# A change to a kernel

A Trainium2 kernel in raw Bass. Each change is traced through the code before it is run; then its result is given, and at the end why.

## The inputs

From the reference program:

~~~python
D_MODEL = 2048
BATCH = 1
SEQ = 256
DEPTH = 1
CTX_LEN = 256
GRID_W = 64
MIX_WIDTH = D_MODEL
MLSTM_HEAD_DIM = 128
MLSTM_HEADS = (MIX_WIDTH // 2) // MLSTM_HEAD_DIM
MLSTM_WIDTH = MLSTM_HEADS * MLSTM_HEAD_DIM
MLSTM_CHUNK = 128
DIFF_V_DIM = 128
DIFF_QK_DIM = DIFF_V_DIM // 2
DIFF_HEADS = (MIX_WIDTH - MLSTM_WIDTH) // DIFF_V_DIM
DIFF_WIDTH = DIFF_HEADS * DIFF_V_DIM
ROPE_FREQS = DIFF_QK_DIM // 4
ROPE_BASE = 10000.0
Q_BLOCK = 128
D_FF = 5632
CONV_W = 3
N_MOD = 6
EPS = 1e-6
OFF_MQ = 0
OFF_MK = MLSTM_WIDTH
OFF_MV = 2 * MLSTM_WIDTH
OFF_MO = 3 * MLSTM_WIDTH
OFF_MG = 4 * MLSTM_WIDTH
OFF_DQ = OFF_MG + 4 * MLSTM_HEADS
OFF_DK = OFF_DQ + DIFF_HEADS * 2 * DIFF_QK_DIM
OFF_DV = OFF_DK + DIFF_HEADS * 2 * DIFF_QK_DIM
IN_COLS = OFF_DV + DIFF_WIDTH
DEPTH_2 = 2
ROPE_THETA = 10000.0
GQA_HEADS = 8
GQA_KV_HEADS = 2
GQA_GROUP = GQA_HEADS // GQA_KV_HEADS
GQA_HEAD_DIM = 128
GQA_WIDTH = GQA_HEADS * GQA_HEAD_DIM
MLA_HEADS = 8
MLA_NOPE_DIM = 128
MLA_ROPE_DIM = 64
def setup_inputs(seed=0):
    out = dict(first_inputs(seed))
    for name, value in second_inputs(seed + 1).items():
        if name != "x":
            out[name + "_2"] = value
    return out
def setup_inputs(seed=0):
    import zlib
    import numpy as np
    out = dict(_drawn_inputs(seed))
    spreads = {}
    factors = {'g_pre_mix': 4.003,
     'g_post_mix': 3.4,
     'conv_qk_b': 8.0,
     'g_mlstm': 6.493,
     'lambda_q1': 8.0,
     'lambda_k1': 2.952,
     'lambda_q2': 2.944,
     'g_diff': 4.935,
     'g_pre_ffn': 2.818,
     'g_post_ffn': 3.78,
     'conv_ffn_b': 7.447,
     'ctx_2': 4.299,
     'b_ada_2': 8.0,
     'norm_g_2': 8.0,
     'q_gain_2': 8.0,
     'k_gain_2': 8.0,
     'cq_gain_2': 8.0,
     'ckv_gain_2': 8.0,
     'w_uq_2': 3.735,
     'final_g_2': 2.911}
    for name, (base, spread) in spreads.items():
        noise = np.random.default_rng([zlib.crc32(name.encode()), seed]).standard_normal(out[name].shape)
        drawn = base * np.exp(spread * noise) if base else spread * noise
        out[name] = __import__('jax').numpy.asarray(drawn.astype(out[name].dtype))
    for name, factor in factors.items():
        out[name] = (out[name] * factor).astype(out[name].dtype)
    return out
~~~

## The kernel

This version passes the check below. Parts that the changes do not touch are left out, as marked.

~~~python
import math
from contextlib import ExitStack
import numpy as np
import concourse.bass as bass
from concourse import mybir
F32 = mybir.dt.float32
F32R = mybir.dt.float32r
I32 = mybir.dt.int32
ACT = mybir.ActivationFunctionType
ALU = mybir.AluOpType
AX_X = mybir.AxisListType.X
P = 128
D = 2048
KT = D // P
LAT_TILES = (0, 1)
# ... lines 16 to 20 left out
D_FF = 5632
FF_TILES = D_FF // P
# ... lines 23 to 36 left out
TURN_AFTER = 2
LEAD = 4
LAM_INIT = 0.8 - 0.6 * math.exp(-0.0)
C_IDENT, C_TRIU, C_TRIL = 0, 128, 256
# ... lines 41 to 66 left out
        for at, n in ((C_GROPE, 32), (C_MROPE, 16)):
# ... lines 68 to 76 left out
    def __init__(self, kind, w, ktiles, col, width, tiles, lhs, act, dve, pe=None, pool=None, store=None):
        self.kind, self.w, self.ktiles, self.col, self.width = kind, w, ktiles, col, width
        self.tiles, self.lhs = tiles, lhs
        self.act, self.dve, self.pe, self.pool, self.store = act, dve, pe, pool, store
        self.n_units = ktiles if kind == "F" else (ktiles + UNIT_K - 1) // UNIT_K
# ... lines 82 to 84 left out
        self.both, self.fma, self.prefill = 0, None, None
# ... lines 86 to 89 left out
        self.bank = 0
        self.number = None
        self.leave_after = LEAVE_AFTER
        self.leave_units = None
        self.later = []
# ... lines 95 to 101 left out
def leave_step(steps, at, g):
    if g.leave_units is None:
        return min(at + g.leave_after, len(steps))
    mains = [i for i, (m, _) in enumerate(steps) if i > at and m.kind != "F"]
    return mains[g.leave_units] if g.leave_units < len(mains) else len(steps)
class Phase:
    def __init__(self, steps, side, first, then, hooks):
        self.steps = steps
        self.hooks = hooks
# ... lines 111 to 123 left out
        for at, (g, j) in enumerate(steps):
            if j == g.n_units - 1:
                turn = g.turn_at if g.kind == "F" else min(at + TURN_AFTER, end)
# ... lines 127 to 138 left out
def build(nc, A):
    ctx = ExitStack()
    with ctx:
        def sem(name):
            return ctx.enter_context(nc.semaphore(name))
        BASE = 16512
        KB = 1024
        S0 = BASE
        R0 = S0 + 14144
        H0 = R0 + 64 * KB
        W0 = H0 + 64 * KB
        SPARE = W0 + 64 * KB
        def place(name, shape, at, dt=F32):
            return nc.alloc_sbuf_tensor_at(name, shape, dt, offset=at)
        bank = ctx.enter_context(nc.psum_tensor("bank", [P, 8 * 512], F32))
        banks = [bank[:, 512 * i:512 * i + 512] for i in range(8)]
        at = [S0]
# ... lines 156 to 170 left out
        ident = cst[:, C_IDENT:C_IDENT + P]
# ... lines 172 to 185 left out
        evac_act = sem("evac_act")
        evac_dve = sem("evac_dve")
# ... lines 188 to 217 left out
        dve_order = sem("dve_order")
# ... lines 219 to 224 left out
        conv_in = sem("conv_in")
        conv_out = sem("conv_out")
# ... lines 227 to 274 left out
        def chain(eng, who, ins):
            counts[who] += 1
            ins.then_inc(order[who], 1)
            eng.wait_ge(order[who], counts[who])
# ... lines 279 to 314 left out
        def gemms(mains, sums=(), lead=8, tail=3, rest=4, side=None, first=None, then=None, start=(), hooks=None, hosts=None, prev=(), fill=0, ready=None, late=None, needs=None):
# ... lines 316 to 365 left out
        def aux_dmas(eng, pairs):
            for dst, src in pairs:
                eng.dma_start(dst, src).then_inc(aux_landed, 16)
# ... lines 369 to 384 left out
        def head_norms(dve, parts, stats, scratch, after=None):
# ... lines 386 to 455 left out
        later = [
# ... lines 457 to 468 left out
        V_QKW, V_QKB, V_CQ, V_CKV, V_FFW, V_FFB = 128, 176, (192, 196), (200, 204), 256, 256 + 3 * 88
# ... lines 470 to 472 left out
        def s0_pe(e):
            e.wait_ge(c_landed, 16 * len(c_rows))
            e.transpose(banks[0][:, 0:128], vrows[:, 0, :], ident).then_inc(t_pe, 1)
        def s0_act_loads(e):
            for dst, src in c_rows:
                e.dma_start(dst, src).then_inc(c_landed, 16)
        def s0_act(e):
# ... lines 480 to 483 left out
            e.activation(c_wide[:, :, 0:2], sc_t[:, 0:32].rearrange("p (v k) -> p k v", v=2), ACT.Copy).then_inc(t_act, 1)
# ... lines 485 to 489 left out
        def vec_pe(e):
            e.wait_ge(aux_landed, 16 * len(later))
            for copied in norm_copy:
                e.wait_ge(copied, KT // 2)
            for i, (b, n, _) in enumerate(VB[1:]):
                e.transpose(banks[4 + i][:, 0:n], vrows[0:n, b, :], ident[0:n, 0:n]).then_inc(t_pe, 1)
# ... lines 496 to 512 left out
        def step(who, n=1):
# ... lines 514 to 516 left out
        def mod_groups(w, b, pair, vecs):
            out = []
            for q in range(D // 512):
                for blk, vec in vecs:
# ... lines 521 to 527 left out
                    def act(e, g, i=i):
                        if i >= 2:
                            e.wait_ge(mod_out, i - 1)
                        e.activation(mrow[i % 2][0:32 * MOD_COLS, :], banks[g.bank][0:32 * MOD_COLS, :], ACT.Copy).then_inc(row_ready, 1)
# ... lines 532 to 540 left out
                    def dve(e, g, i=i, vec=vec, q=q):
                        e.wait_ge(mod_out, i + 1)
                        turned = banks[g.bank + 1][:, :].rearrange("p (k r) -> p k r", r=P)
# ... lines 544 to 554 left out
        def sum_groups(w, b, pair, blk, vec=None, both=0, row=None, gain=None):
            out = []
            for half in range(D // FMA_W):
# ... lines 558 to 564 left out
                turned = max(acc_used[a] for a in mine)
# ... lines 566 to 570 left out
                def pool(e, mine=mine, turned=turned, zeroed=zeroed, col=col, row0=row0, half=half):
                    if turned:
                        e.wait_ge(sum_out, turned)
# ... lines 574 to 598 left out
                def pe(e, g, mine=mine):
                    e.wait_ge(fma_done, g.fmas[-1])
                    e.wait_ge(evac_act, g.banks_from.number + 1)
                    e.wait_ge(evac_dve, g.banks_from.number + 1)
                    if g.number:
                        e.wait_ge(sum_evac, g.number)
# ... lines 605 to 618 left out
                def dve(e, g, mine=mine, half=half, row0=row0):
                    e.wait_ge(sum_out, g.number + 1)
# ... lines 621 to 636 left out
                def store(e, g, mine=mine, half=half):
                    e.wait_ge(sum_evac, g.number + 1)
# ... lines 639 to 647 left out
        def gate_load(dst, row, n, need):
            def pool(e):
                e.wait_ge(rows_stored, 16 * need)
                for i in range(n):
                    e.dma_start(dst[:, i, :], gate_rows[row + i:row + i + 1, :].broadcast_to([P, D])).then_inc(gate_landed, 16)
# ... lines 653 to 660 left out
        def norm_join(group0, X, nt, z, tmp, hi, lo, gain, v_shift, v_scale, pre, late, spin):
# ... lines 662 to 664 left out
            segs = [(0, 2 * P, 0)] + ([(2 * P, 4 * P, 1)] if nt == 4 else [])
# ... lines 666 to 668 left out
                def dve(e):
                    if q >= 2:
                        e.wait_ge(norm_tr, kb + 2 * q - 2)
                    for t in range(nt):
                        last = e.tensor_scalar(z[:, q % 2, t, :], X[:, t, 2 * P * q:2 * P * q + 2 * P], tiny[:, 56 + t:57 + t], None, ALU.mult)
                    last.then_inc(norm_rows, 1)
                return dve
            def first_dve(e):
# ... lines 677 to 680 left out
                e.wait_ge(sum_evac, late.number + 1)
# ... lines 682 to 684 left out
            def spin_pe(e):
                before = group0.banks_from
                e.wait_ge(evac_act, before.number + 1)
                e.wait_ge(evac_dve, before.number + 1)
# ... lines 689 to 730 left out
            def hooks(steps):
                def parts(at):
# ... lines 733 to 736 left out
                    for q in range(KT // 2):
                        yield "pe", at(group0, max(q - 1, 0)), turn_pe(q)
                        later = 0 if q < 2 else at(group0, 7) + 1 if q == 7 else at(group0, q + 1)
# ... lines 740 to 748 left out
        def turn_piece(X, tiles, k, hi, lo, scale):
# ... lines 750 to 756 left out
            def act(e, bank):
                e.wait_ge(lat_tr, n)
                e.activation(hi[:, k, 0:w], bank[:, 0:w], ACT.Copy, scale=vecT[:, scale + k:scale + k + 1]).then_inc(lat_hi, 1)
            def dve(e, bank):
                e.wait_ge(lat_hi, n)
                e.scalar_tensor_tensor(lo[:, k, 0:w], bank[:, 0:w], vecT[:, scale + k:scale + k + 1],
                                       hi[:, k, 0:w].bitcast(F32), ALU.mult, ALU.subtract).then_inc(lat_lo, 1)
            return pe, act, dve
        def rows_piece(X, hi, lo):
# ... lines 766 to 771 left out
            def act(e, bank):
                e.wait_ge(lat_tr, n)
                e.activation(hi[:, :], bank[:, :], ACT.Copy).then_inc(lat_hi, 1)
            def dve(e, bank):
                e.wait_ge(lat_hi, n)
                e.tensor_tensor(lo[:, :], bank[:, :], hi[:, :].bitcast(F32), ALU.subtract).then_inc(lat_lo, 1)
            return pe, act, dve
        def turn_join(group0, X, tiles, hi, lo, order, held=0, more=None):
# ... lines 780 to 796 left out
            def hi_act(q):
                def act(e):
                    for i in (2 * q, 2 * q + 1):
                        e.wait_ge(cat_tr, base + i + 1)
                        e.activation(hi[:, 2 * order[q] + i % 2, 0:w], banks[b0 + i % 4][:, 0:w], ACT.Copy).then_inc(cat_hi_done, 1)
                return act
            def lo_dve(q):
                def dve(e):
                    for i in (2 * q, 2 * q + 1):
                        k = 2 * order[q] + i % 2
                        e.wait_ge(cat_hi_done, base + i + 1)
                        e.tensor_tensor(lo[:, k, 0:w], banks[b0 + i % 4][:, 0:w], hi[:, k, 0:w].bitcast(F32),
                                        ALU.subtract).then_inc(cat_lo_done, 1)
                return dve
            def hooks(steps):
                def parts(at):
                    for q in range(KT // 2):
                        yield "pe", at(group0, max(q - 2, 0)), turn_pe(q)
                        later = at(group0, 7) + 1 if q == 7 else at(group0, q + 1)
# ... lines 816 to 822 left out
            def turned(e):
                e.wait_ge(cat_tr, base + KT)
            return hooks, ready, turned
        def act_copies(dst, func=ACT.Copy):
            def act(e, g):
                for j, t in enumerate(g.tiles):
                    if j % 2 == 0:
                        last = e.activation(dst(t), banks[g.bank + j][:, 0:g.width], func)
                last.then_inc(evac_act, 1)
            return act
        def dve_copies(dst):
            def dve(e, g):
                for j, t in enumerate(g.tiles):
                    if j % 2 == 1:
                        last = e.tensor_copy(dst(t), banks[g.bank + j][:, 0:g.width])
                last.then_inc(evac_dve, 1)
            return dve
        def proj(w, ktiles, col, width, tiles, lhs, dst):
            return Group("A", w, ktiles, col, width, tiles, lhs, act_copies(dst), dve_copies(dst))
        def proj_act(w, ktiles, col, width, tiles, lhs, dst):
            def act(e, g):
                for j, t in enumerate(g.tiles):
                    last = e.activation(dst(t), banks[g.bank + j][:, 0:g.width], ACT.Copy)
                last.then_inc(evac_act, 1)
            def dve(e, g):
                e.sem_inc(evac_dve, 1)
            return Group("A", w, ktiles, col, width, tiles, lhs, act, dve)
        a_items, a_heads, a_kheads = [0], [0], [0]
        def attention(nheads, qtiles, key_tiles, comps, scale, q_of, k_of, v_of, out_of, bufs, group=1, pool=None, extra={}, ahead=0, probs_free=None):
# ... lines 852 to 865 left out
            if C == 2:
                q_bank, k_bank, scores_banks, turned, products = banks[7], banks[1], ((2, 3), (4, 5)), (0, 0), (6, 6)
            else:
                q_bank, k_bank, scores_banks, turned, products = banks[0], banks[1], ((2,), (3,)), (4, 5), (6, 7)
# ... lines 870 to 928 left out
            def act_kcopy(e, h):
# ... lines 930 to 932 left out
                e.activation(kT[:, kidx(h) % 2, 0:keys], k_bank[:, 0:keys], ACT.Copy).then_inc(a_kcopy, 1)
# ... lines 934 to 947 left out
            def act_trcopy(e, i):
# ... lines 949 to 952 left out
                e.activation(PT[:, i % 2, 0:keys], banks[turned[i % 2]][:, 0:keys], ACT.Copy).then_inc(a_trcopy, 1)
# ... lines 954 to 1011 left out
        def queries_nope_rope(nq, qn, qr_of, q_hi, q_lo, qr, k_hi, k_lo, kr_hi, kr_lo):
# ... lines 1013 to 1021 left out
            def act(e, h):
                if h >= 2:
                    e.wait_ge(a_scores, ib + (h - 1) * nq)
                e.activation(q_hi[:, h % 2, 0:w], qn[:, h, 0:w], ACT.Copy)
                e.wait_ge(a_prep, hb + h + 1)
                e.activation(qr[:, h % 2, 0:w], q_bank[:, 0:w], ACT.Copy).then_inc(a_qhi, 1)
            def dve(e, h):
                e.wait_ge(a_qhi, sb + h + 1)
                low = qr[64:128, h % 2, 0:w]
                e.tensor_tensor(low, q_bank[64:128, 0:w], low.bitcast(F32), ALU.subtract)
                e.tensor_tensor(q_lo[:, h % 2, 0:w], qn[:, h, 0:w], q_hi[:, h % 2, 0:w].bitcast(F32),
                                ALU.subtract).then_inc(a_qcopy, 1)
# ... lines 1034 to 1040 left out
        def queries_grouped(nq, q_of, k_of, scale, q_hi, q_lo, k_hi, k_lo, k_free):
# ... lines 1042 to 1058 left out
            def act(e, h):
                e.wait_ge(a_prep, hb + h + 1)
                if h % 4 == 0:
                    e.activation(k_hi[:, h // 4, :], k_bank[:, :], ACT.Copy).then_inc(a_khi, 1)
                if h >= 2:
                    e.wait_ge(a_scores, ib + (h - 1) * nq)
                e.activation(q_hi[:, h % 2, 0:w], q_bank[:, 0:w], ACT.Copy, scale=scale).then_inc(a_qhi, 1)
            def dve(e, h):
                if h % 4 == 0:
                    e.wait_ge(a_khi, khb + h // 4 + 1)
                    e.tensor_tensor(k_lo[:, h // 4, :], k_bank[:, :], k_hi[:, h // 4, :].bitcast(F32), ALU.subtract).then_inc(a_kcopy, 1)
                e.wait_ge(a_qhi, sb + h + 1)
                e.scalar_tensor_tensor(q_lo[:, h % 2, 0:w], q_bank[:, 0:w], scale, q_hi[:, h % 2, 0:w].bitcast(F32),
                                       ALU.mult, ALU.subtract).then_inc(a_qcopy, 1)
# ... lines 1073 to 1077 left out
        def layer_attention(qtiles, keys_of, queries, v_of, out_of, bufs, gates, gate_col, gates_out, extra={}, ahead=0, probs_free=None):
# ... lines 1079 to 1087 left out
            score_banks, turned, products = (2, 3), (4, 5), (6, 7)
# ... lines 1089 to 1104 left out
            def pe_scores(e, i):
                h, n = items[i]
                _, c, keys = span_of(i)
# ... lines 1108 to 1152 left out
            def act_trcopy(e, i):
# ... lines 1154 to 1157 left out
                e.activation(PT[:, i % 2, 0:keys], banks[turned[i % 2]][:, 0:keys], ACT.Copy).then_inc(a_trcopy, 1)
# ... lines 1159 to 1220 left out
        hT_hi = place("b1_hT_hi", [P, KT, TOK], H0, F32R)
        hT_lo = place("b1_hT_lo", [P, KT, TOK], H0 + 32 * KB, F32R)
        junk1 = place("b1_junk", [P, D], W0 + 32 * KB)
        tmp1 = place("b1_tmp", [P, 4, TOK], W0 + 40 * KB)
        xT = place("b1_xT", [P, KT, TOK], H0 + 32 * KB)
# ... lines 1226 to 1229 left out
        def start_squares(e):
            for t in range(4):
                start_square(e, t)
            e.sem_inc(norm_sq, 1)
# ... lines 1234 to 1237 left out
            def dve(e):
                e.tensor_scalar(x1[:, t, :], x1[:, t, :], tiny[:, 56 + t:57 + t], None, ALU.mult).then_inc(norm_x, 1)
            return dve
        XB = 6
        def start_turn(k0, k1):
            def pe(e):
                e.wait_ge(norm_x, 4)
                for k in range(k0, k1):
                    if k >= XB:
                        e.wait_ge(norm_copy[k % 2], (k - XB) // 2 + 1)
                    for t in range(4):
                        mm = e.transpose(banks[2 + k % XB][:, P * t:P * t + P], x1[:, t, P * k:P * k + P], ident)
                    mm.then_inc(norm_tr, 1)
            return pe
        def start_copy_act(k):
            def act(e):
                e.wait_ge(norm_tr, k + 1)
                e.activation(xT[:, k, :], banks[2 + k % XB][:, :], ACT.Copy).then_inc(norm_copy[0], 1)
            return act
        def start_copy_dve(k):
            def dve(e):
                e.wait_ge(norm_tr, k + 1)
                e.tensor_copy(xT[:, k, :], banks[2 + k % XB][:, :]).then_inc(norm_copy[1], 1)
            return dve
        def start_scales(q):
            def dve(e):
                sc = modv[:, 1, QK * q:QK * q + QK, :]
                g = vecT[:, V_GMIX + QK * q:V_GMIX + QK * q + QK].unsqueeze(2).broadcast_to([P, QK, 2])
                e.wait_ge(mod_evac_dve, 2 * q + 2)
                e.scalar_tensor_tensor(sc, sc, 1.0, g, ALU.add, ALU.mult).then_inc(norm_mod, 1)
            return dve
        def start_affine(k):
            def act(e):
# ... lines 1271 to 1274 left out
                for c in range(2):
                    s = slice(256 * c, 256 * c + 256)
                    last = e.activation(tmp1[:, k % 4, s], xT[:, k, s], ACT.Identity,
# ... lines 1278 to 1308 left out
        for q in range(2):
            gs.append(proj(w_in, KT, OFF_DQ + 512 * q, 512, LAT_TILES, lhs1,
# ... lines 1311 to 1319 left out
        def drope_dve(e):
            e.wait_ge(evac_act, dk_group.number + 1)
            e.wait_ge(evac_dve, dk_group.number + 1)
            for src in (o1[:, :, 1024:2048], dk[:, :, :]):
                for t in LAT_TILES:
# ... lines 1325 to 1330 left out
                    for half in range(2):
                        for ax in range(2):
                            chain(e, "dve", e.tensor_tensor(
                                r5[:, :, ax, half, :], x5[:, :, ax, 1 - half, :],
                                s4[:, ax, half, :].unsqueeze(1).broadcast_to([P, 16, 16]), ALU.mult))
# ... lines 1336 to 1341 left out
        whole = lambda g: [(g, j) for j in range(g.n_units)]
# ... lines 1343 to 1354 left out
        hooks = {"pe": {}, "act": {}, "dve": {}, "pool": {}}
        def hook(hooks, who, at, what):
            hooks[who].setdefault(at, []).append(what)
# ... lines 1358 to 1361 left out
        for at, k0, k1 in ((9, 0, 6), (12, 6, 12), (15, 12, 16)):
# ... lines 1363 to 1388 left out
        at = len(start) + 8
        hook(hooks, "act", at, vec_act)
        hook(hooks, "dve", at, lam_dve)
        hook(hooks, "pool", len(start) + 1, mods_out)
        for n, m in enumerate(mods):
            m.bank = 0
            m.banks_from = mods[n - 1] if n else None
        dq0.bank, dk0.bank = 2, 4
        for m in mods:
            m.plain = set(range(m.n_units))
        dq1.banks_from, dk1.banks_from = mods[-1], dk0
        gemms([dq1, dk1] + gs[4:6], sums_mix + sums_ffn[0:1], hosts=[(8, 7), (15, 8), (23, 8)], side=(dk_group, drope_dve, 1), then=rows_out, start=start, hooks=hooks, needs=needs)
        bufs1 = (place("b1_qT", [P, 2, 256], W0 + 48 * KB), place("b1_kT", [P, 2, TOK], W0 + 50 * KB),
                 place("b1_P", [P, 2, 2, TOK], W0 + 54 * KB), place("b1_PT", [P, 2, TOK], W0 + 62 * KB))
        attention(HEADS, LAT_TILES, ALL_TILES, 2, 64.0 ** -0.5,
                  lambda h, t: o1[:, t, 1024 + HD * h:1024 + HD * h + HD], lambda h, t: dk[:, t, HD * h:HD * h + HD],
                  lambda h, t: dv[:, t, HD * h:HD * h + HD],
                  lambda h, t: o1[:, t, 1024 + HD * h:1024 + HD * h + HD], bufs1)
        mq = place("b1_mq", [P, 8, 256], W0 + 16 * KB)
        mk = place("b1_mk", [P, 8, TOK], W0 + 24 * KB)
        mv = place("b1_mv", [P, 4, HEADS, HD + 1], W0 + 40 * KB)
# ... lines 1410 to 1430 stand in the diff
                                                           ALU.mult, ALU.add))
                    e.scalar_tensor_tensor(d[:, :, 0:255], u[:, :, 1:256],
                                           vecT[:, w_at + 2 * ntile_feat + f:w_at + 2 * ntile_feat + f + 1],
                                           d[:, :, 0:255], ALU.mult, ALU.add).then_inc(conv_out, 1)
            return n, act_part, dve_part
        def conv_group_qk(col, feat0, dst, tiles, kscale):
            ntok = P * len(tiles)
            n, ap, dp = conv_evac(None, V_QKW, V_QKB, 16, feat0, dst, ntok)
            n_conv[1] += 1
            def act(e, g):
                ap(e, g)
                e.wait_ge(conv_in, 4 * n + 4)
                e.sem_inc(evac_act, 1)
            def rest(e):
                dp(e, g, (2, 3))
                e.wait_ge(conv_out, 4 * n + 4)
                e.sem_inc(evac_dve, 1)
            def silu(js):
                def act(e):
                    e.wait_ge(conv_out, 4 * n + js.stop)
                    last = e.activation(dst[:, js, :], dst[:, js, :], ACT.Silu)
                    if kscale:
                        chain(e, "act", last)
                        last = e.activation(dst[:, js, :], dst[:, js, :], ACT.Copy, scale=HD ** -0.5)
                    last.then_inc(silu_out, 1) if js.stop == 4 else None
                return act
            g = Group("B", w_in, KT, col, 512, tiles, lhs1, act, lambda e, g: dp(e, g, (0, 1)))
            g.later = [("dve", 1, rest), ("act", 1, silu(slice(0, 2))), ("act", 2, silu(slice(2, 4)))]
            return g
        def mq_groups():
            return [conv_group_qk(512 * q, 4 * q, mq[:, 4 * q:4 * q + 4, :], LAT_TILES, False) for q in range(2)]
# ... lines 1462 to 1464 left out
        def gT_act(e, g):
            e.activation(gT[:, :], banks[g.bank][0:32, :], ACT.Copy).then_inc(evac_act, 1)
        def gT_dve(e, g):
            e.sem_inc(evac_dve, 1)
        mg = Group("B", w_in, KT, OFF_MG, 32, ALL_TILES, lhs1, gT_act, gT_dve)
        def mv_copy(q):
            def act(e, g):
                for j in (0, 2):
                    last = e.activation(mv[:, j, 4 * q:4 * q + 4, 0:HD],
                                        banks[g.bank + j][:, :].rearrange("p (h d) -> p h d", d=HD), ACT.Copy)
                last.then_inc(evac_act, 1)
            def dve(e, g):
                for j in (1, 3):
                    last = e.tensor_copy(mv[:, j, 4 * q:4 * q + 4, 0:HD],
                                         banks[g.bank + j][:, :].rearrange("p (h d) -> p h d", d=HD))
                last.then_inc(evac_dve, 1)
            return Group("A", w_in, KT, 2048 + 512 * q, 512, ALL_TILES, lhs1, act, dve)
        def act_only(dst, func):
            def act(e, g):
                for j, t in enumerate(g.tiles):
                    last = e.activation(dst(t), banks[g.bank + j][:, 0:g.width], func)
                last.then_inc(evac_act, 1)
            def dve(e, g):
                e.wait_ge(unit_used, g.units[-1] + 1)
                e.sem_inc(evac_dve, 1)
            return act, dve
        def mo_group(q):
            a, d_ = act_only(lambda t, q=q: mo[:, t, 512 * q:512 * q + 512], ACT.Sigmoid)
            return Group("A", w_in, KT, 3072 + 512 * q, 512, LAT_TILES, lhs1, a, d_)
# ... lines 1494 to 1502 left out
            def act(e):
                for h in range(HEADS):
                    last = e.activation(o1[:, 0, HD * h:HD * h + HD], o1[:, t, 1024 + HD * h:1024 + HD * h + HD], ACT.Square,
                                        accum_out=tiny[:, 8 * t + h:8 * t + h + 1])
                last.then_inc(diff_sq, 1)
                e.wait_ge(diff_sq, t + 1)
# ... lines 1509 to 1514 left out
            def dve(e):
                e.wait_ge(aux_landed, n_aux_gd)
                for h in range(h0, h0 + 4):
                    x = o1[:, t, 1024 + HD * h:1024 + HD * h + HD]
                    last = e.scalar_tensor_tensor(x, x, tiny[:, 16 + 8 * t + h:17 + 8 * t + h], gdb[:, :], ALU.mult, ALU.mult)
                chain(e, "dve", last)
# ... lines 1521 to 1535 left out
        onehot = place("b1_onehot", [HEADS, HEADS, P], H0)
        M_rows = place("b1_M_rows", [HEADS, 2, 2, P], H0 + 18 * KB)
        CH = [(2, 3, 0, 1), (3, 2, 1, 0)]
        EDGE = [P - 1, 0]
        gmb = place("b1_gmb", [P, 1024], H0 + 52 * KB)
        sq = place("b1_sq", [P, HD], H0 + 57 * KB)
# ... lines 1542 to 1545 left out
        def gates_turn_pe(e):
            e.wait_ge(evac_act, mg.number + 1)
            for t in range(4):
                mm = e.transpose(banks[1][:, 32 * t:32 * t + 32], gT[:, P * t:P * t + P], ident[0:32, 0:32])
# ... lines 1550 to 1562 left out
        def gates_rows_pe(e):
            e.wait_ge(t_dve, g_dve + 2)
            for d in range(2):
                for t in range(4):
                    e.matmul(banks[d][0:HEADS, P * t:P * t + P], la[:, 2 * t + d, :], tri[d], start=True, stop=True)
                    mm = e.transpose(banks[2 + d][0:HEADS, P * t:P * t + P], iv[:, 2 * t + d, :], ident)
# ... lines 1569 to 1581 left out
            def dve(e):
                e.tensor_tensor(f[:, :, sh:P], a_[:, :, sh:P], a_[:, :, 0:P - sh], ALU.max)
                e.tensor_copy(f[:, :, 0:sh], a_[:, :, 0:sh])
                e.tensor_tensor(b[:, :, 0:P - sh], b_[:, :, 0:P - sh], b_[:, :, sh:P], ALU.max)
                chain(e, "dve", e.tensor_copy(b[:, :, P - sh:P], b_[:, :, P - sh:P]))
# ... lines 1587 to 1654 left out
        def later_hooks(hooks, steps):
            mains = [(at, g, j) for at, (g, j) in enumerate(steps) if g.kind != "F"]
            for at, g, j in mains:
                if j == g.n_units - 1:
                    leave = min(at + LEAVE_AFTER, len(steps))
                    units = [at_ for at_, _, _ in mains if at_ > leave]
                    for who, behind, what in g.later:
                        hook(hooks, who, units[behind - 1] if behind <= len(units) else len(steps), what)
# ... lines 1663 to 1756 left out
        def m_act(e):
# ... lines 1758 to 1770 left out
            def b(i):
# ... lines 1772 to 1775 left out
                e.activation(Cn[:, i % 2, :, :], banks[3][:, 0:258].rearrange("p (c t) -> p c t", c=2),
                             ACT.Copy).then_inc(m_act_b, 1)
            def c(i):
# ... lines 1779 to 1782 left out
                for j in range(2):
                    last = e.activation(ti[:, i % 2, j, :], banks[6][:, 129 * j:129 * j + 129], ACT.Copy,
# ... lines 1785 to 1792 left out
            e.activation(M_rows[:, :, :, :], Mrow[:, :, :, :], ACT.Copy).then_inc(t_act, 1)
# ... lines 1794 to 1862 left out
        cat_hi = place("b1_cat_hi", [P, KT, 256], H0, F32R)
        cat_lo = place("b1_cat_lo", [P, KT, 256], H0 + 16 * KB, F32R)
# ... lines 1865 to 1874 left out
        def residual_load(X, x_src, gate, row, stored):
            need = aux_total(1)
            def pool(e):
                aux_dmas(e, [(X[:, 0:2, :], x_src.rearrange("(t p) d -> p t d", p=P))])
                gate_load(gate, row, 1, stored)(e)
            return pool, need
        def gated_group(w, ktiles, i, lhs, u, gate, gates):
            n = n_seen["swap"] = n_seen.get("swap", 0) + 1
            def act(e, g):
# ... lines 1884 to 1890 left out
                last.then_inc(evac_act, 1)
            def dve(e, g):
                if i == 0:
                    e.wait_ge(gate_landed, 16 * gates)
                c = slice(512 * i, 512 * i + 512)
                e.tensor_tensor(u[:, 0, c], banks[g.bank][:, :], gate[:, 0, c], ALU.mult).then_inc(first_gated, 1)
                e.wait_ge(second_squared, n)
                e.tensor_tensor(u[:, 1, c], banks[g.bank + 1][:, :], gate[:, 0, c], ALU.mult).then_inc(evac_dve, 1)
            return Group("A", w, ktiles, 512 * i, 512, LAT_TILES, lhs, act, dve)
        def residual(last_group, u, X, out, junk, need, ctx_done=None):
# ... lines 1901 to 1906 left out
            def act(e):
                for n, (t, h) in enumerate(halves):
                    e.wait_ge(norm_res, rb + n + 1)
                    chain(e, "act", e.activation(junk[:, :], out[:, t, 1024 * h:1024 * h + 1024], ACT.Square,
                                                 accum_out=tiny[:, 8 + n:9 + n]))
                e.sem_inc(norm_sq, 1)
            def dve(e):
                e.wait_ge(evac_act, last_group.number + 1)
# ... lines 1915 to 1932 left out
        y1 = place("b1_y", [P, 2, D], H0 + 32 * KB)
        X1 = place("b1_X", [P, 2, D], H0 + 48 * KB)
# ... lines 1935 to 1937 left out
        for g in gs_out:
            g.order = diff_first
        def mix(at):
            yield "dve", at(gs_out[0], 2), mix_pre
            yield "pool", at(gs_out[0], 7) + 1, turned0
            yield "pool", at(gs_out[0], 7) + 1, res1
        join0, ready0, turned0 = turn_join(gs_out[0], o1, LAT_TILES, cat_hi, cat_lo, diff_first, held=4, more=mix)
        res1, need1 = residual_load(X1, x_dram, gate1, 0, rows_mix)
        sums_ffn[3].late = True
        gemms(gs_out, sums_ffn[3:4], hosts=[(9, 18)], hooks=join0, ready=ready0)
        f_hi = place("f_hT_hi", [P, KT, 256], H0, F32R)
        f_lo = place("f_hT_lo", [P, KT, 256], H0 + 16 * KB, F32R)
        junk3 = place("f_junk", [P, 1024], W0 + 16 * KB)
        tmp3 = place("f_tmp", [P, 4, 256], W0 + 8 * KB)
        z3 = place("f_z", [P, 2, 2, 2 * P], W0 + 20 * KB)
        pre1 = residual(gs_out[3], y1, X1, X1, junk3, need1)
        a_hi = place("f_a_hi", [P, FF_TILES, 256], H0 + 32 * KB, F32R)
        a_lo = place("f_a_lo", [P, FF_TILES, 256], H0 + 76 * KB, F32R)
        fg = place("f_gate", [P, 4, 256], H0 + 120 * KB)
# ... lines 1957 to 1990 stand in the diff
                e.tensor_tensor(fv_[:, :, :], fv_[:, :, :], fg[:, :, :], ALU.mult).then_inc(ffn_mult, 1)
            def cast2(e):
                e.wait_ge(ffn_mult, j + 1)
                e.activation(a_hi[:, 4 * j:4 * j + 4, :], fv_[:, :, :], ACT.Copy).then_inc(ffn_cast, 1)
            def low2(e):
# ... lines 1996 to 2005 stand in the diff
            gs += ff_groups(j)
# ... lines 2007 to 2013 stand in the diff
        def ready_prods(e, k):
            e.wait_ge(prods, k // 4 + 1)
        y2 = place("f_y", [P, 2, D], H0)
        X2 = place("f_X", [P, 2, D], H0 + 16 * KB)
        gate2 = place("f_gatebc", [P, 1, D], W0 + 56 * KB)
        X3 = place("l0_X", [P, 4, D], W0)
        load2, need2 = residual_load(X2, x_spill, gate2, 1, rows_ffn)
        def res2(e):
            e.wait_ge(prods, FF_TILES // 4)
            e.wait_ge(unit_used, gs_up[-1].units[-1] + 1)
            load2(e)
        gs_down = [gated_group(A["w_down"][0], FF_TILES, q, (a_hi, a_lo), y2, gate2, 2) for q in range(4)]
        ctx_free = 11
        def ctx_load(e):
            e.wait_ge(unit_used, gs_down[3].units[ctx_free - 1] + 1)
            e.dma_start(X3[:, 2:4, :], A["ctx_2"][0].rearrange("(t p) d -> p t d", p=P)).then_inc(ctx2_landed, 16)
        def ctx_squares(t):
            def act(e):
                e.wait_ge(ctx2_landed, 16)
                b = gs_down[3].bank
                for i in range(4):
                    chain(e, "act", e.activation(banks[b + 2 + i % 2][:, :], X3[:, 2 + t, 512 * i:512 * i + 512], ACT.Square,
                                                 accum_out=tiny[:, 12 + 4 * t + i:13 + 4 * t + i]))
                e.sem_inc(ctx_sq, 1)
# ... lines 2038 to 2052 left out
        def layer(l, RA, RB, X, pre_norm, prev, late):
            last = l == 1
            tag = f"l{l}"
            qt = LAT_TILES if last else ALL_TILES
# ... lines 2057 to 2077 left out
            def squares(e, g, stat, parts):
                n = len(g.tiles)
                for j in list(range(0, n, 2)) + list(range(1, n, 2)):
                    if j == 1:
                        e.wait_ge(evac_dve, g.number + 1)
# ... lines 2083 to 2085 left out
                last.then_inc(evac_act, 1)
            def normed(ktiles, col, width, tiles, dst, stat, parts):
                def act(e, g):
                    for j, t in enumerate(g.tiles):
                        if j % 2 == 0:
                            last = e.activation(dst(t), banks[g.bank + j][:, 0:g.width], ACT.Copy)
                    chain(e, "act", last)
                    squares(e, g, stat, parts)
                return Group("A", w, ktiles, col, width, tiles, lhs, act, dve_copies(dst))
            def kv_act(e, g):
                for j in (0, 2):
                    e.activation(k[:, j, :], banks[g.bank + j][:, 0:256], ACT.Copy)
                    last = e.activation(v[:, j, :], banks[g.bank + j][:, 256:512], ACT.Copy)
                chain(e, "act", last)
                squares(e, g, lambda t, h: ms_h[:, 8 * nq + 2 * t + h:8 * nq + 2 * t + h + 1], [(0, HD), (HD, 2 * HD)])
            def kv_dve(e, g):
# ... lines 2102 to 2104 left out
                x_.then_inc(evac_dve, 1)
            heads4 = [(HD * h, HD * h + HD) for h in range(4)]
            gs = [Group("A", w, KT, 1024, 512, ALL_TILES, lhs, kv_act, kv_dve)]
# ... lines 2108 to 2114 left out
            for i, (c, dcol) in enumerate(((1536, 0), (2048, 512), (3648, 1024), (4160, 1536))):
                n = n_gst[0]
                n_gst[0] += 1
                def g_act(e, g, i=i, n=n):
# ... lines 2119 to 2122 left out
                    x_.then_inc(evac_act, 1)
                def g_dve(e, g):
                    e.wait_ge(unit_used, g.units[-1] + 1)
                    e.sem_inc(evac_dve, 1)
                def g_pool(e, g, n=n, dcol=dcol):
                    e.wait_ge(evac_act, g.number + 1)
                    e.dma_start(g_spill[0:P * nq, dcol:dcol + 512].rearrange("(t p) d -> p t d", p=P),
                                gst[n % 2][:, :, :]).then_inc(g_stored[n % 2], 16)
                gs.append(Group("A", w, KT, c, 512, qt, lhs, g_act, g_dve, store=g_pool))
# ... lines 2132 to 2150 left out
            def heads_rsqrt(e):
                e.wait_ge(evac_act, q_group.number + 1)
# ... lines 2153 to 2157 left out
                def dve(e):
                    for x, y in heads:
                        last = e.scalar_tensor_tensor(x, x, y, gain, ALU.mult, ALU.mult)
                    chain(e, "dve", last)
# ... lines 2162 to 2165 left out
            def kr_rope(e):
                e.wait_ge(evac_act, kr_group.number + 1)
                for t in LAT_TILES:
# ... lines 2169 to 2171 left out
            def lat_rsqrt(e):
                e.wait_ge(evac_act, kr_group.number + 1)
                chain(e, "dve", e.tensor_tensor(ms_l[:, nq:nl], ms_l[:, nq:nl], ckv_rest, ALU.add))
                rsqrt_start(e, ms_l, y_l, t_l, 1.0 / 512)
            def lat_rsqrt_rest(e):
                rsqrt_steps(e, ms_l, y_l, t_l, 2)
                e.sem_inc(lat_rs, 1)
            def lat_scale(i0, i1):
                def act(e):
                    e.wait_ge(lat_rs, rs_now)
                    e.wait_ge(evac_dve, kr_group.number + 1)
                    for i in range(i0, i1):
                        x_ = cq[:, i, :] if i < nq else ckv[:, i - nq, :]
                        e.activation(x_, x_, ACT.Copy, scale=y_l[:, i:i + 1]).then_inc(lat_scaled, 1)
# ... lines 2186 to 2188 left out
            def in_hooks(steps):
# ... lines 2190 to 2198 left out
                for t in LAT_TILES:
                    work += heads_rope(kh[t], t) + heads_rope(qh[t], t)
                for n, what in enumerate(work):
                    hook(hooks, "dve", main_units(steps, 3 + (2 * n if last else n), q_group), what)
# ... lines 2203 to 2242 left out
            def q_nope(h0):
                def act(e, g):
                    for j in range(4):
                        last = e.activation(qn[:, h0 + j, :], banks[g.bank + j][:, 0:P * nq], ACT.Copy, scale=mla_scale)
                    last.then_inc(evac_act, 1)
                def dve(e, g):
                    e.sem_inc(evac_dve, 1)
# ... lines 2250 to 2252 left out
            def q_rope():
                def act(e, g):
# ... lines 2255 to 2260 left out
                    last.then_inc(evac_act, 1)
                def dve(e, g):
                    e.sem_inc(evac_dve, 1)
# ... lines 2264 to 2266 left out
            def k_nope(h0):
                kn = n_seen["k_nope"] = n_seen.get("k_nope", 0) + 4
                def act(e, g):
                    for j in range(4):
                        last = e.activation(k_hi[:, h0 + j, :], banks[g.bank + j][:, :], ACT.Copy)
                        last.then_inc(k_hi_done, 1)
                    e.wait_ge(k_hi_done, kn)
                    e.sem_inc(evac_act, 1)
                def dve(e, g):
                    for j in range(4):
                        e.wait_ge(k_hi_done, kn - 3 + j)
                        last = e.tensor_tensor(k_lo[:, h0 + j, :], banks[g.bank + j][:, :], k_hi[:, h0 + j, :].bitcast(F32),
                                               ALU.subtract)
                    last.then_inc(evac_dve, 1)
# ... lines 2281 to 2291 left out
            def qr_ready(e):
                e.wait_ge(evac_act, uq_group.number + 1)
# ... lines 2294 to 2320 left out
            gate = place(tag + "_gate", [P, 1 if last else 2, D], RA + 32 * KB)
# ... lines 2322 to 2339 left out
            def res_act(i):
                def act(e, g):
                    for j, t in enumerate(g.tiles):
                        e.wait_ge(res_out, n_res + nq * i + j + 1)
                        chain(e, "act", e.activation(rj[:, :], Xr[:, t, 512 * i:512 * i + 512], ACT.Square,
                                                     accum_out=tiny[:, 4 * t + i:4 * t + i + 1]))
                    e.sem_inc(evac_act, 1)
                return act
            def res_dve(i):
                def dve(e, g):
# ... lines 2350 to 2359 left out
                    e.sem_inc(evac_dve, 1)
                return dve
            def final(i):
                def dve(e):
                    c = slice(512 * i, 512 * i + 512)
                    for t in LAT_TILES:
                        x_ = e.tensor_tensor(zf[:, t, c], Xr[:, t, c], fg_[:, c], ALU.mult)
                    chain(e, "dve", x_)
# ... lines 2368 to 2372 left out
            join, ready_cat, turned = turn_join(gs[0], o, qt, c_hi, c_lo, list(range(8)), more=loads_at)
            def sums_in(e):
                e.wait_ge(evac_act, out_group.number + 1)
# ... lines 2376 to 2391 left out
            def fin_act(e):
                e.wait_ge(fin_out, 1)
                for h in range(2):
                    c = slice(1024 * h, 1024 * h + 1024)
                    e.activation(zf[:, 1, c], zf[:, 1, c], ACT.Copy, scale=tiny[:, 61:62]).then_inc(fin_act_out, 1)
# ... lines 2397 to 2415 left out
        def split_and_leave(e, who, phase, split, leave, side=None):
# ... lines 2417 to 2434 left out
        def barrier(e, who, n, wait=True):
            if who == "pool":
                e.sem_inc(stage_done, 1)
# ... lines 2438 to 2441 left out
        def walk(e, who, do_gemms, split=None):
            n_bar = 0
            pending = False
            for at, (kind, how, what) in enumerate(program):
# ... lines 2446 to 2448 left out
                else:
                    if pending:
                        n_bar += 1
                        barrier(e, who, n_bar)
# ... lines 2453 to 2467 left out
                    barrier(e, who, n_bar, wait=who != "pe" or ready is None)
        block = ctx.enter_context(nc.Block())
        @block.sync
        def _(sp):
# ... lines 2472 to 2504 left out
        def act_split(e, g, j):
# ... lines 2506 to 2511 left out
            e.activation(slot(w_hi[u % SPLIT_SLOTS], g.width), slot(raw[s % RAW_SLOTS], g.width),
                         ACT.Copy).then_inc(hi_ready, 1)
        def used(e, g):
            if g.kind == "M":
                e.wait_ge(plain_used, g.plains[g.n_units - 1])
# ... lines 2517 to 2524 left out
        def _(act):
# ... lines 2526 to 2543 left out
        def _(dve):
            walk(dve, "dve", lambda e, ph: split_and_leave(e, "dve", ph, dve_split, dve_leave, ph.side), dve_split)
        @block.gpsimd
        def _(pool):
# ... lines 2548 to 2605 left out
        def _(pe):
            def run(e, phase, g, j):
                if (g, j) in phase.needs:
                    phase.needs[g, j](e)
                if j == 0 and g.sums_from is not None:
                    e.wait_ge(sum_evac, g.sums_from.number + 1)
                if j == 0 and g.banks_from is not None:
                    before = g.banks_from
                    if before.kind == "M":
                        e.wait_ge(row_ready, before.number + 1)
                        if g.kind != "M":
                            e.wait_ge(mod_evac_dve, before.number + 1)
                    else:
                        e.wait_ge(evac_act, before.number + 1)
                        e.wait_ge(evac_dve, before.number + 1)
# ... lines 2621 to 2666 left out
~~~

## The check

Each version is built for the chip and then run in the instruction-level simulator with its race detector on. The run must end, and the outputs must be finite and agree with the reference within bounds. A version can fail by a data race, a semaphore race, a deadlock, NaN or inf, wrong values, a read of memory that it has not written, or a refusal by the build. The simulator fills memory that was never written with NaN and refuses most reads of bytes that still belong to an earlier tile. The race detector takes semaphore waits and drains, with what follows from them, as order. Queue order serves between TensorE's matmuls and transposes, except in the row-tile case below; on another engine it does not order a compute instruction's write after an earlier compute instruction's read, whatever the distance. It also counts as data races, when nothing orders them, two engines on one PSUM bank and 32-partition quadrant, reads included; two matmuls from different row tiles of one tiling mode into one bank and quadrant; and two Pool instructions in which different Q7 cores both read or both write the same 16 partitions, the cores being counted from each operand's start partition. A wait on an engine's compute instruction covers its earlier compute instructions. Most reads of SBUF or PSUM bytes last written under another tensor's name are refused, padding included.

## Change 1, to the kernel above

~~~diff
--- before.py
+++ after.py
@@ -1410,21 +1410,25 @@
         mo = place("b1_mo", [P, 2, 1024], W0 + 57472)
         gt = place("b1_gt", [P, 4, 32], SPARE + 1536)
         n_conv = [0, 0]
-        def conv_evac(g, w_at, b_at, ntile_feat, feat0, dst, ntok):
+        def plain_source(g, j):
+            return banks[g.bank + j][:, :]
+        def conv_evac(g, w_at, b_at, ntile_feat, feat0, dst, ntok, source=plain_source):
             n = n_conv[0]
             n_conv[0] += 1
             segs = ntok // 256
-            def act_part(e, g):
-                for j in range(4):
+            def act_part(e, g, js=range(4)):
+                for j in js:
                     f = feat0 + j
-                    e.activation(dst[:, j, :], banks[g.bank + j][:, 0:ntok], ACT.Identity,
+                    if source is not plain_source and j >= 2:
+                        e.wait_ge(conv_out, 4 * n + j - 1)
+                    e.activation(dst[:, j, :], source(g, j)[:, 0:ntok], ACT.Identity,
                                  bias=vecT[:, b_at + f:b_at + f + 1],
                                  scale=vecT[:, w_at + ntile_feat + f:w_at + ntile_feat + f + 1]).then_inc(conv_in, 1)
             def dve_part(e, g, js=range(4)):
                 for j in js:
                     f = feat0 + j
                     e.wait_ge(conv_in, 4 * n + j + 1)
-                    u = banks[g.bank + j][:, 0:ntok].rearrange("p (s t) -> p s t", s=segs)
+                    u = source(g, j)[:, 0:ntok].rearrange("p (s t) -> p s t", s=segs)
                     d = dst[:, j, :].rearrange("p (s t) -> p s t", s=segs)
                     chain(e, "dve", e.scalar_tensor_tensor(d[:, :, 1:256], u[:, :, 0:255],
                                                            vecT[:, w_at + f:w_at + f + 1], d[:, :, 1:256],
@@ -1957,34 +1961,60 @@
         fv_ = place("f_val", [P, 4, 256], H0 + 124 * KB)
         w_up = A["w_up"][0]
         prods = sem("ffn_prods")
+        tokens = [place(f"f_tokens{i}", [P, FF_TILES // 4, 2, 512], H0 + (32 + 44 * i) * KB) for i in range(2)]
+        up_turned = sem("up_turned")
+        up_groups = [0]
+        def turned_features(g, j):
+            return banks[g.bank + 2 + j % 2][:, 256 * (j // 2):256 * (j // 2) + 256]
+        def up_group(j, half, conv):
+            n = up_groups[0]
+            up_groups[0] += 1
+            out = tokens[half][:, j, :, :]
+            def act(e, g):
+                e.activation(out[:, 0, :], banks[g.bank][:, :], ACT.Copy).then_inc(evac_act, 1)
+            def dve(e, g):
+                e.tensor_copy(out[:, 1, :], banks[g.bank + 1][:, :]).then_inc(evac_dve, 1)
+            g = Group("A", w_up, KT, D_FF * half + 512 * j, 512, LAT_TILES, (f_hi, f_lo), act, dve)
+            def turn(e):
+                e.wait_ge(evac_act, g.number + 1)
+                e.wait_ge(evac_dve, g.number + 1)
+                if n >= 2:
+                    e.wait_ge(conv_out, 4 * (conv - 2) + 4)
+                for f in range(4):
+                    for t in range(2):
+                        mm = e.transpose(turned_features(g, f)[:, P * t:P * t + P], out[:, t, P * f:P * f + P], ident)
+                mm.then_inc(up_turned, 1)
+            def turned(e):
+                e.wait_ge(up_turned, n + 1)
+            return g, turn, turned
         def ff_groups(j):
-            n1, ap1, dp1 = conv_evac(None, V_FFW, V_FFB, 88, 4 * j, fg, 256)
+            n1, ap1, dp1 = conv_evac(None, V_FFW, V_FFB, 88, 4 * j, fg, 256, turned_features)
+            gate, gate_turn, gate_turned = up_group(j, 0, n1)
             s = n_conv[1]
             n_conv[1] += 1
-            def act1(e, g):
+            def act1(e):
                 if j > 0:
                     e.wait_ge(prods, j)
-                ap1(e, g)
-                e.wait_ge(conv_in, 4 * n1 + 4)
-                e.sem_inc(evac_act, 1)
-            def conv1(e):
-                dp1(e, gate, (2, 3))
-                e.wait_ge(conv_out, 4 * n1 + 4)
-                e.sem_inc(evac_dve, 1)
+                gate_turned(e)
+                ap1(e, gate, (0, 1))
+            def act1_rest(e):
+                ap1(e, gate, (2, 3))
+            def conv1(js):
+                return lambda e: dp1(e, gate, js)
             def silu1(e):
                 e.wait_ge(conv_out, 4 * n1 + 4)
                 e.activation(fg[:, :, :], fg[:, :, :], ACT.Silu).then_inc(silu_out, 1)
-            n2, ap2, dp2 = conv_evac(None, V_FFW, V_FFB, 88, FF_TILES + 4 * j, fv_, 256)
-            def act2(e, g):
+            n2, ap2, dp2 = conv_evac(None, V_FFW, V_FFB, 88, FF_TILES + 4 * j, fv_, 256, turned_features)
+            val, val_turn, val_turned = up_group(j, 1, n2)
+            def act2(e):
                 if j > 0:
                     e.wait_ge(prods, j)
-                ap2(e, g)
-                e.wait_ge(conv_in, 4 * n2 + 4)
-                e.sem_inc(evac_act, 1)
-            def conv2(e):
-                dp2(e, val, (2, 3))
-                e.wait_ge(conv_out, 4 * n2 + 4)
-                e.sem_inc(evac_dve, 1)
+                val_turned(e)
+                ap2(e, val, (0, 1))
+            def act2_rest(e):
+                ap2(e, val, (2, 3))
+            def conv2(js):
+                return lambda e: dp2(e, val, js)
             def mult2(e):
                 e.wait_ge(conv_out, 4 * n2 + 4)
                 e.wait_ge(silu_out, s + 1)
@@ -1996,10 +2026,9 @@
                 e.wait_ge(ffn_cast, j + 1)
                 e.tensor_tensor(a_lo[:, 4 * j:4 * j + 4, :], fv_[:, :, :], a_hi[:, 4 * j:4 * j + 4, :].bitcast(F32),
                                 ALU.subtract).then_inc(prods, 1)
-            gate = Group("B", w_up, KT, 512 * j, 512, LAT_TILES, (f_hi, f_lo), act1, lambda e, g: dp1(e, g, (0, 1)))
-            val = Group("B", w_up, KT, D_FF + 512 * j, 512, LAT_TILES, (f_hi, f_lo), act2, lambda e, g: dp2(e, g, (0, 1)))
-            gate.later = [("dve", 1, conv1), ("act", 2, silu1)]
-            val.later = [("dve", 1, conv2), ("dve", 3, mult2), ("act", 5, cast2), ("dve", 5, low2)]
+            gate.later = [("pe", 2, gate_turn), ("act", 6, act1), ("dve", 6, conv1((0, 1))), ("act", 7, act1_rest), ("dve", 7, conv1((2, 3))), ("act", 8, silu1)]
+            val.later = [("pe", 2, val_turn), ("act", 6, act2), ("dve", 6, conv2((0, 1))), ("act", 7, act2_rest), ("dve", 7, conv2((2, 3))),
+                         ("dve", 9, mult2), ("act", 11, cast2), ("dve", 11, low2)]
             return [gate, val]
         gs = []
         for j in range(FF_TILES // 4):
@@ -2007,7 +2036,12 @@
         join1, ready1 = norm_join(gs[0], X1, 2, z3, tmp3, f_hi, f_lo, V_GFFN, 3, 4, pre1, sums_ffn[3], 8)
         def up_hooks(steps):
             hooks = join1(steps)
-            later_hooks(hooks, steps)
+            mains = [(at, g, j) for at, (g, j) in enumerate(steps) if g.kind != "F"]
+            for i, (_, g, j) in enumerate(mains):
+                if j == g.n_units - 1:
+                    for who, behind, what in g.later:
+                        at = mains[i + 1 + behind][0] if i + 1 + behind < len(mains) else len(steps)
+                        hook(hooks, who, at, what)
             return hooks
         gemms(gs, sums_post + sums_l0[0], lead=12, hooks=up_hooks, ready=ready1, prev=gs_out[2:4], fill=3, late=sums_ffn[3])
         gs_up = gs
~~~

### Trace

**Step 1. The hunks.**
- Hunk 1: `conv_evac` gains `source`. `act_part` gains `js` and, for a non-plain source with j >= 2, a wait on `conv_out`. Both parts read `source(g, j)`.
- Hunk 2: `tokens[0]` and `tokens[1]` ([P, 11, 2, 512]) are placed at H0+32 KB and H0+76 KB. `up_turned`, `turned_features` (banks g.bank+2 and +3) and `up_group` (kind "A") are added. The acts and convs become hooks, and `evac_act`/`evac_dve` now follow plain copies.
- Hunk 3: the two "B" groups go away, and `later` lists with PE entries replace theirs.
- Hunk 4: `later_hooks` is replaced, in this phase, by placement at `mains[i + 1 + behind]`.

**Step 2. Space and names.** One `tokens` tensor is 11·2·512·4 = 45056 bytes, or 44 KB. `tokens[0]` covers H0+32 to 76 KB, exactly `a_hi`. `tokens[1]` covers 76 to 120 KB, exactly `a_lo`. `fg` starts at 120 KB. Slice j is 4 KB in either view, so `tokens[0][:, j]` has the bytes of `a_hi[:, 4j:4j+4]`.

Does anything read tokens after `a_hi` takes the bytes? The only token reads are the transposes of `turn`. `cast2` waits `ffn_mult`, `mult2` waits `conv_out` 4·n2+4 and `silu_out`, and those stand behind both `up_turned` counts. `low2` waits `ffn_cast`. Each slice is replaced after its last read, and the later read of `a_hi` is under its own name.

**Step 3. Older tenants.** `y1` is at 32 to 48 KB and `X1` at 48 to 64 KB. `tmp3` is at W0+8 KB = H0+72 to 76, `junk3` at H0+80 to 84, `z3` at 84 to 88. Gate 0's copy can run only once group 0 has finished, which needs all of `f_hi` and `f_lo`, so the norm's compute reads are over. `tokens[0][:, 4]` starts over X1 at gate 4, the ninth group. Its ordering against the spill of X1 to `x_spill` rests on lines left out. The removed code held no wait for that spill, so none was lost. The new DVE write into this region comes after several `conv_in` waits on ACT.

**Step 4. Channels and features.** Kind "A" puts token tile t in banks[g.bank+t], features on the free axis. `out[:, t, 128f:128f+128]` transposed gives feature tile f on partitions and tokens at 128t. `turned_features(g, f)` is bank+2+f%2, columns 256·(f//2): f=0 to +2 at 0, f=1 to +3 at 0, f=2 to +2 at 256, f=3 to +3 at 256. Together these are 256 tokens per feature, as `conv_evac` expects with ntok=256 and segs=1. The transposes are fp32 in and out with an fp32 `ident`, 128×128, and each writes its own columns, so cleared bits in the bank do no harm. The PSUM reads in the convolution have one PSUM operand each. Values hold.

**Step 5. ACT against DVE on the two banks.** For conv index n: ACT f=0 reads +2 and raises `conv_in` to 4n+1; DVE f=0 then reads +2 while ACT f=1 reads +3. DVE f=1 waits 4n+2. ACT f=2 waits `conv_out` 4n+1, so DVE f=0 has left +2. ACT f=3 waits 4n+2, so DVE f=1 has left +3. DVE f=2 waits `conv_in` 4n+3. Does f=2 on ACT meet DVE f=1? That is +2 against +3. Every sharing is closed by `e.wait_ge(conv_out, 4 * n + j - 1)` or the `conv_in` wait.

**Step 6. Reuse of +2 and +3 by transposes.** Turn n waits `conv_out` 4·(conv−2)+4. Gate and val draw consecutive `n_conv[0]` values, so conv−2 is the group two back, on the same bank set if the sets alternate. Its last DVE read is complete, and its ACT reads came before. For n = 0 and 1 there is no wait. The norm's turns must be consumed before group 0 can finish. The next main group on this set writes only +0 and +1, whose copies it awaits through `banks_from`.

**Step 7. Hook order.** The calls `at(gs_out[0], 7) + 1` suggest eight units per 16-ktile group. Gate j's last unit at index i: turn at val j unit 2, act1 at unit 6, rest at 7, silu at next gate unit 0. Val j−1's mult2, cast2 and low2 (i+10, i+12, i+12) fall on val j units 1, 3 and 3, ahead of act1's `prods` >= j at unit 6. Val j: turn at unit 2 of gate j+1 and act2 at unit 6, with `prods` j satisfied long before. For j=0 there is no prods wait. `fg` is thus rewritten only after mult2 j−1, `fv_` only after low2 j−1.

PE at i+3 waits for the ACT and DVE copies. These occur LEAVE_AFTER steps on, and the printed lines do not give that number. ACT and DVE need no result of the blocked hook until i+7, so no cycle appears with a small value. act_rest at i+8 waits on DVE work hooked at i+7, also without a cycle.

**Step 8. The tail.** For val 10 every entry lands at `len(steps)`. ACT order is silu1, act2, act2_rest, cast2; DVE order is conv (0,1), (2,3), mult2, low2. The dependencies run forward through both. `val_turn` needs PE to serve hooks at `len(steps)`; that loop is in lines left out. `turn` for main groups is `min(at + TURN_AFTER, end)`, which suggests end positions are served. The down phase cannot use slice 10 before `prods` = 11, by `ready_prods`.

**Step 9. Sum groups in this phase.** `sums_post + sums_l0[0]` also turn in PSUM. Their `pe` waits `evac_act` and `evac_dve` of `banks_from`, and the next main group waits `sum_evac` through `sums_from`. So they borrow a set after evacuation and before its next group. That window now also holds turned features in +2 and +3, and evacuation is signalled before the turn. Do the sums write +2 or +3? Their bank indices are in lines left out. If they stay in +0 or +1, nothing conflicts; otherwise a PSUM overlap would follow, since no printed wait joins `conv_out` with the sums. This remains open.

**Step 10. The other caller.** `conv_group_qk` passes no source, so `plain_source` returns the same bank slice, and the added wait is skipped. `js=range(4)` keeps its ACT loop. Nothing moves there.

**Step 11. Forecast.** The printed arithmetic, lifetimes, counts and bank hand-offs all close. The riskiest new access is PE writing +2/+3 after evacuation has been announced; against the previous convolution it is closed by `e.wait_ge(conv_out, 4 * (conv - 2) + 4)`. What is left is a possible bank race with the sum groups, and behind it a missing PE tail hook. Neither is shown, so a pass is expected, with a data race as the main alternative.

Verdict before the run: it passes the check (chance of passing: 66 in 100).

### Result

The version passed the check. It also gave the right result on a Trainium2 chip.

## Why change 1 passed

A near version failed with a data race:

~~~text
PsumBankConflict: PSUM bank conflict (core 0): DVE READ(bank) and the earlier Activation READ(bank) both use PSUM bank 6, partitions 0-31, and nothing orders them: the earlier instruction is Activation instruction #577 and engine DVE is only synchronized with Activation instructions through #576.
Prior Instruction I-3693 : ACT Activation out=[dt.float32@f_gate_139_set+256:[[1024, 128], [1, 256]]] in=[dt.float32@bank_set+3328:[[4096, 128], [1, 256]], dt.float32@vecT_50_set+521:[[608, 128], [1, 1]], dt.float32@vecT_50_set+345:[[608, 128], [1, 1]], 0] func=ActivationFunctionType.Identity  update:S[conv_in]++1
[cut]
~~~

From that version to this one (the hunks that bear on the fault; 3 others are left out):

~~~diff
--- before.py
+++ after.py
@@ -1411,11 +1411,15 @@
         gt = place("b1_gt", [P, 4, 32], SPARE + 1536)
         n_conv = [0, 0]
-        def conv_evac(g, w_at, b_at, ntile_feat, feat0, dst, ntok, source=lambda g, j: banks[g.bank + j][:, :]):
+        def plain_source(g, j):
+            return banks[g.bank + j][:, :]
+        def conv_evac(g, w_at, b_at, ntile_feat, feat0, dst, ntok, source=plain_source):
             n = n_conv[0]
             n_conv[0] += 1
             segs = ntok // 256
-            def act_part(e, g):
-                for j in range(4):
+            def act_part(e, g, js=range(4)):
+                for j in js:
                     f = feat0 + j
+                    if source is not plain_source and j >= 2:
+                        e.wait_ge(conv_out, 4 * n + j - 1)
                     e.activation(dst[:, j, :], source(g, j)[:, 0:ntok], ACT.Identity,
                                  bias=vecT[:, b_at + f:b_at + f + 1],
@@ -1962,5 +1966,5 @@
         up_groups = [0]
         def turned_features(g, j):
-            return banks[g.bank + 2 + j // 2][:, 256 * (j % 2):256 * (j % 2) + 256]
+            return banks[g.bank + 2 + j % 2][:, 256 * (j // 2):256 * (j // 2) + 256]
         def up_group(j, half, conv):
             n = up_groups[0]
~~~

The change moves the convolution's input into two PSUM banks that ACT and DVE both read. DVE follows ACT by one feature.

In the near version features 0 and 1 shared a bank through `j // 2`. The message's ACT read starts at `bank_set+3328`, which is 6·512+256. That is bank 6 at column 256, with output `f_gate...+256`, so it is feature 1 of a gate group whose `g.bank` is 4. Feature 0 raised `conv_in`, which released DVE. DVE was synchronized only through ACT #576 while #577 read the same bank. The DVE instruction is not named; it is likely the feature 0 convolution, reading columns 0 to 255.

Now `banks[g.bank + 2 + j % 2]` puts neighbouring features in different banks. `e.wait_ge(conv_out, 4 * n + j - 1)` holds ACT feature 2 until DVE feature 0 is done, and ACT feature 3 until DVE feature 1 is done. DVE features 2 and 3 are held by their own `conv_in` waits. Either line without the other would leave a shared bank open (not run).

The deciding rule is that two engines may not use one bank and quadrant unordered, reads included. It comes from the message, and the Trainium skill's PSUM page says the same: ScalarE-read with VectorE-read raises a collision.

The trace in hindsight. The forecast was right. Step 5 decided it: it pairs the `j % 2` banks with the `conv_in` and `conv_out` waits feature by feature.

Step 3 left the order of the `x_spill` store against `tokens[0][:, 4]` to omitted lines. Step 6 guessed at the alternation of bank sets ("if the sets alternate") and at the consumption of the norm's turns. Step 7 did not know LEAVE_AFTER, and steps 8 and 9 left the PE tail hook and the sum groups' banks open.

The pass settles that, as built, the hooks at `len(steps)` are served and the checker finds no race with the sums or the store. It does not show which omitted line orders the store.

To carry over. When two engines read features packed into shared PSUM banks one step apart, list for each feature which bank each engine is in, and check that every pair is in different banks or 32-partition quadrants, or ordered, as by a wait, whichever engine comes first, even if both only read.
